# A change to a kernel

A Trainium2 kernel in Tile. Each change is traced through the code before it is run; then its result is given, and at the end why.

## The inputs

From the reference program:

~~~python
D_MODEL = 1024
BATCH = 1
SEQ = 1024
DEPTH = 1
MEM_LEN = 256
HEAD_DIM = 64
POOL_WINDOWS = (2, 4, 8, 16)
POOL_GROUPS = len(POOL_WINDOWS)
POOL_WIDTH = D_MODEL // 4
POOL_CH = POOL_WIDTH // POOL_GROUPS
SB_WIDTH = D_MODEL // 2
SB_HEADS = SB_WIDTH // HEAD_DIM
MEM_HEADS = 4
MEM_WIDTH = D_MODEL // 4
MEM_HEAD_DIM = MEM_WIDTH // MEM_HEADS
MIX_WIDTH = POOL_WIDTH + SB_WIDTH + MEM_WIDTH
IN_SPLITS = (POOL_WIDTH, POOL_WIDTH, SB_WIDTH, SB_WIDTH, SB_WIDTH, SB_WIDTH, MEM_WIDTH, MEM_WIDTH)
IN_WIDTH = sum(IN_SPLITS)
Q_BLOCK = 128
EPS = 1e-6
kernel_name = "hybrid_pool_stickbreak_memory_layer"
_drawn_inputs = setup_inputs
def setup_inputs(seed: int = 0) -> dict:
    key = jax.random.key(seed)
    ks = jax.random.split(key, 12)
    f32 = jnp.float32
    x = jax.random.normal(ks[0], (BATCH, SEQ, D_MODEL), f32)
    mem = jax.random.normal(ks[1], (BATCH, MEM_LEN, D_MODEL), f32)
    norm_g = 1.0 + 0.02 * jax.random.normal(ks[2], (DEPTH, D_MODEL), f32)
    w_in = jax.random.normal(ks[3], (DEPTH, D_MODEL, IN_WIDTH), f32) * D_MODEL ** -0.5
    pool_w = jax.random.normal(ks[4], (DEPTH, POOL_GROUPS, POOL_CH, POOL_CH), f32) * POOL_CH ** -0.5
    pool_scale = 1.0 + 0.1 * jax.random.normal(ks[5], (DEPTH, POOL_WIDTH), f32)
    mem_norm_g = 1.0 + 0.02 * jax.random.normal(ks[6], (DEPTH, D_MODEL), f32)
    w_mem_kv = jax.random.normal(ks[7], (DEPTH, D_MODEL, 2 * MEM_WIDTH), f32) * D_MODEL ** -0.5
    q_norm_g = 1.0 + 0.02 * jax.random.normal(ks[8], (DEPTH, MEM_HEAD_DIM), f32)
    k_norm_g = 1.0 + 0.02 * jax.random.normal(ks[9], (DEPTH, MEM_HEAD_DIM), f32)
    w_out = jax.random.normal(ks[10], (DEPTH, MIX_WIDTH, D_MODEL), f32) * MIX_WIDTH ** -0.5
    return {"x": x, "mem": mem, "norm_g": norm_g, "w_in": w_in, "pool_w": pool_w,
            "pool_scale": pool_scale, "mem_norm_g": mem_norm_g, "w_mem_kv": w_mem_kv,
            "q_norm_g": q_norm_g, "k_norm_g": k_norm_g, "w_out": w_out}
def setup_inputs(seed=0):
    import zlib
    import numpy as np
    out = dict(_drawn_inputs(seed))
    spreads = {}
    factors = {'norm_g': 5.183, 'mem_norm_g': 8.0, 'q_norm_g': 8.0, 'k_norm_g': 8.0}
    for name, (base, spread) in spreads.items():
        noise = np.random.default_rng([zlib.crc32(name.encode()), seed]).standard_normal(out[name].shape)
        drawn = base * np.exp(spread * noise) if base else spread * noise
        out[name] = __import__('jax').numpy.asarray(drawn.astype(out[name].dtype))
    for name, factor in factors.items():
        out[name] = (out[name] * factor).astype(out[name].dtype)
    return out
~~~

## The kernel

This version passes the check below.

~~~python
from contextlib import ExitStack
import concourse.bass as bass
import concourse.tile as tile
from concourse import mybir
from concourse.masks import make_identity
from concourse._compat import with_exitstack
F32 = mybir.dt.float32
F32R = mybir.dt.float32r
AF = mybir.ActivationFunctionType
ALU = mybir.AluOpType
AX = mybir.AxisListType
P = 128
S = 1024
D = 1024
KD = D // P
NT = S // P
M = 256
HD = 64
EPS = 1e-6
@with_exitstack
def layer_kernel(
    ctx: ExitStack,
    tc: tile.TileContext,
    x: bass.AP,
    mem: bass.AP,
    norm_g: bass.AP,
    w_in: bass.AP,
    pool_w: bass.AP,
    pool_scale: bass.AP,
    mem_norm_g: bass.AP,
    w_mem_kv: bass.AP,
    q_norm_g: bass.AP,
    k_norm_g: bass.AP,
    w_out: bass.AP,
    out: bass.AP,
):
    nc = tc.nc
    const = ctx.enter_context(tc.tile_pool(name="const", bufs=1))
    pool = ctx.enter_context(tc.tile_pool(name="pool", bufs=1))
    psum = ctx.enter_context(tc.tile_pool(name="psum", bufs=1, space=bass.MemoryType.PSUM))
    xv = x[0]
    outv = out[0]
    w_in_v = w_in[0].rearrange("(k p) e -> p k e", p=P)
    w_out_v = w_out[0].rearrange("(e p) d -> p e d", p=P)
    w_kv_v = w_mem_kv[0].rearrange("(k p) e -> p k e", p=P)
    def f(ap):
        return ap.bitcast(F32)
    def ps_pj(name):
        return psum.tile([P, 512], F32, tag="pj", name=name, bufs=2)
    def ps_z(name):
        return psum.tile([P, 1024], F32, tag="z", name=name, bufs=2)
    def ps_tr(name):
        return psum.tile([P, 512], F32, tag="tr", name=name, bufs=1)
    def ps_av(name):
        return psum.tile([P, 512], F32, tag="av", name=name, bufs=1)
    bufs = {"wr": 2, "wh": 2, "wl": 2, "be": 4}
    def slot(tag, name, dt=F32):
        return pool.tile([P, 1024], dt, tag=tag, name=name, bufs=bufs.get(tag, 1))
    def slot2(tag, name, dt=F32):
        return pool.tile([P, 2048], dt, tag=tag, name=name)
    ctx.enter_context(tc.manual_schedule(engines={mybir.EngineType.PE}))
    ident = const.tile([P, P], F32, name="ident")
    make_identity(nc, ident[:])
    grow = const.tile([20, P], F32, name="grow")
    nc.scalar.dma_start(grow[0:8, :], norm_g[0].rearrange("(k p) -> k p", p=P))
    nc.scalar.dma_start(grow[8:16, :], mem_norm_g[0].rearrange("(k p) -> k p", p=P))
    nc.scalar.dma_start(grow[16:18, :], pool_scale[0].rearrange("(k p) -> k p", p=P))
    for c in range(2):
        nc.scalar.dma_start(grow[18:19, c * HD : (c + 1) * HD], q_norm_g[0:1, :])
        nc.scalar.dma_start(grow[19:20, c * HD : (c + 1) * HD], k_norm_g[0:1, :])
    mhalf = const.tile([P, 16], F32, name="mhalf")
    nc.gpsimd.memset(mhalf[:], -0.5)
    diag = const.tile([P, 1024], F32, name="diag")
    nc.gpsimd.memset(diag[:], 0.0)
    nc.gpsimd.affine_select(
        out=diag[:, 895:1024],
        in_=diag[:, 895:1024],
        pattern=[[-1, P + 1]],
        compare_op=ALU.not_equal,
        fill=1.0,
        base=0,
        channel_multiplier=1,
    )
    bones = const.tile([P, 2], F32, name="bones")
    nc.gpsimd.memset(bones[:], 0.0)
    nc.gpsimd.memset(bones[0:HD, 0:1], 1.0)
    nc.gpsimd.memset(bones[HD:P, 1:2], 1.0)
    cnt = const.tile([P, 32], F32, name="cnt")
    for r in range(2):
        nc.gpsimd.iota(
            cnt[:, r * 16 : r * 16 + 16],
            pattern=[[1, 16]],
            base=1,
            channel_multiplier=0,
            allow_small_or_imprecise_dtypes=True,
        )
        for h in range(2):
            w = 2 << (2 * r + h)
            rows = slice(h * HD, (h + 1) * HD)
            nc.vector.tensor_scalar_min(cnt[rows, r * 16 : r * 16 + 16], cnt[rows, r * 16 : r * 16 + 16], float(w))
    nc.vector.reciprocal(cnt[:], cnt[:])
    gps = ps_tr("gps")
    nc.tensor.transpose(gps[:, 0:20], grow[:], ident[0:20, 0:20])
    gcol = const.tile([P, 24], F32, name="gcol")
    nc.vector.tensor_copy(gcol[:, 0:20], gps[:, 0:20])
    nc.vector.tensor_tensor(gcol[:, 20:21], gcol[:, 18:19], gcol[:, 19:20], op=ALU.mult)
    def rsqrt_cols(ss, n, inv, name):
        r = pool.tile([P, 16], F32, tag="rs", name=f"r_{name}", bufs=4)
        v = pool.tile([P, 16], F32, tag="rsv", name=f"v_{name}", bufs=2)
        t = pool.tile([P, 16], F32, tag="rst", name=f"t_{name}", bufs=2)
        nc.vector.tensor_scalar(v[:, :n], ss, inv, EPS, op0=ALU.mult, op1=ALU.add)
        nc.gpsimd.tensor_tensor(r[:, :n], v[:, :n], mhalf[:, :n], op=ALU.pow)
        nc.vector.tensor_tensor(t[:, :n], r[:, :n], r[:, :n], op=ALU.mult)
        nc.vector.tensor_tensor(t[:, :n], t[:, :n], v[:, :n], op=ALU.mult)
        nc.vector.tensor_scalar(t[:, :n], t[:, :n], -0.5, 1.5, op0=ALU.mult, op1=ALU.add)
        nc.vector.tensor_tensor(r[:, :n], r[:, :n], t[:, :n], op=ALU.mult)
        return r
    def norm_rows(t, name):
        sq = slot("be", f"sq_{name}")
        ss = pool.tile([P, 1], F32, tag="ss", name=f"ss_{name}", bufs=4)
        nc.scalar.activation(sq[:], t, AF.Square, accum_out=ss[:])
        r = rsqrt_cols(ss[:], 1, 1.0 / D, name)
        nc.vector.tensor_scalar_mul(t, t, r[:, 0:1])
    def load_raw(src, name):
        raw = slot("wr", f"wr_{name}")
        nc.sync.dma_start(raw[:], src)
        return raw
    def split_w(raw, name):
        wh = slot("wh", f"wh_{name}", dt=F32R)
        wl = slot("wl", f"wl_{name}", dt=F32R)
        nc.scalar.activation(wh[:], raw[:], AF.Copy)
        nc.gpsimd.tensor_tensor(wl[:], raw[:], f(wh[:]), op=ALU.subtract)
        return wh, wl
    def load_w(src, name):
        return split_w(load_raw(src, name), name)
    def run(steps):
        for _, fn in steps:
            fn()
    def weave(main, fill):
        total = sum(w for w, _ in main)
        whole = sum(c for c, _ in fill)
        done, gone, n = 0.0, 0.0, 0
        for w, fn in main:
            while n < len(fill) and done < whole * gone / total:
                done += fill[n][0]
                fill[n][1]()
                n += 1
            fn()
            gone += w
        run(fill[n:])
    KC = 0.645
    def unit_half(wt, name, th, evac):
        c = slice(th * 512, (th + 1) * 512)
        box = {}
        def step(k):
            if k == 0:
                box["p"] = ps_pj(f"u_{name}_{th}")
            wh, wl = wt()
            pt = box["p"]
            kc = slice(k * P, (k + 1) * P)
            nc.tensor.matmul(pt[:], wh[:, kc], hh[k][:, c], start=(k == 0), stop=False)
            nc.tensor.matmul(pt[:], wh[:, kc], hl[k][:, c], start=False, stop=False)
            nc.tensor.matmul(pt[:], wl[:, kc], hh[k][:, c], start=False, stop=(k == KD - 1))
            if k == KD - 1:
                evac(th, c, pt)
        return [(KC, lambda k=k: step(k)) for k in range(KD)]
    def lazy_w(e0, name):
        box = []
        def get():
            if not box:
                box.append(load_w(w_in_v[:, :, e0 : e0 + P], name))
            return box[0]
        return get
    def unit(e0, name, evac, late=None):
        wt = lazy_w(e0, name)
        a = unit_half(wt, name, 0, evac)
        b = unit_half(wt, name, 1, evac)
        if late is None:
            return a + b, []
        return a + b[:2] + late(0) + b[2:], late(1)
    def chain(units):
        steps, rest = [], []
        for a, late in units:
            steps += a[:2] + rest + a[2:]
            rest = late
        return steps + rest
    def q_evac(qa, qb, extra=None):
        def evac(th, c, pt):
            nc.scalar.activation(qa[0:HD, c], pt[0:HD, :], AF.Copy)
            nc.vector.tensor_tensor(qa[HD:P, c], pt[0:HD, :], f(qa[0:HD, c]), op=ALU.subtract)
            nc.scalar.activation(qb[HD:P, c], pt[HD:P, :], AF.Copy)
            nc.vector.tensor_tensor(qb[0:HD, c], pt[HD:P, :], f(qb[HD:P, c]), op=ALU.subtract)
            if extra is not None:
                extra(th, c, pt)
        return evac
    def k_evac(ka, kb, kl):
        def evac(th, c, pt):
            nc.scalar.activation(ka[0:HD, c], pt[0:HD, :], AF.Copy)
            nc.scalar.activation(kb[HD:P, c], pt[HD:P, :], AF.Copy)
            nc.vector.tensor_tensor(kl[0:HD, c], pt[0:HD, :], f(ka[0:HD, c]), op=ALU.subtract)
            nc.vector.tensor_tensor(kl[HD:P, c], pt[HD:P, :], f(kb[HD:P, c]), op=ALU.subtract)
            nc.sync.dma_start(f(ka[HD:P, c]), f(ka[0:HD, c]))
            nc.sync.dma_start(f(kb[0:HD, c]), f(kb[HD:P, c]))
        return evac
    def v_unit(e0, name, v):
        box = {}
        def evac(th, c, pt):
            vt = pool.tile([P, 512], F32, tag="vt", name=f"vt_{name}_{th}", bufs=1)
            nc.scalar.activation(vt[:], pt[:], AF.Copy)
            box[th] = vt
        def late(th):
            def fn():
                vt = box[th]
                tp = ps_tr(f"tv_{name}_{th}")
                for i in range(4):
                    nc.tensor.transpose(tp[:, i * P : (i + 1) * P], vt[:, i * P : (i + 1) * P], ident[:])
                b = slice(4 * th, 4 * th + 4)
                tpv = tp[:].rearrange("p (b h c) -> p b h c", b=4, h=2)
                nc.scalar.activation(v[:, b, :, 0:HD], tpv, AF.Copy)
                nc.vector.tensor_tensor(v[:, b, :, HD:P], tpv, f(v[:, b, :, 0:HD]), op=ALU.subtract)
            return [(0.43, fn)]
        return unit(e0, name, evac, late)
    def gate_unit(e0, name, g, y=None):
        def evac(th, c, pt):
            nc.scalar.activation(g[:, c], pt[:], AF.Sigmoid)
            nc.vector.tensor_tensor(g[:, c], pt[:], g[:, c], op=ALU.mult)
            if y is not None:
                nc.vector.tensor_tensor(y[:, c], y[:, c], g[:, c], op=ALU.mult)
        return unit(e0, name, evac)
    hh = [slot(f"hh{k}", f"hh{k}", dt=F32R) for k in range(KD)]
    hl = [slot(f"hl{k}", f"hl{k}", dt=F32R) for k in range(KD)]
    xtags = ["G0", "G1", "G2", "G3", "qa1", "qb1", "ka1", "kb1"]
    xt = [slot(xtags[i], f"x{i}") for i in range(NT)]
    mt = [slot(f"Y{i}", f"m{i}") for i in range(2)]
    for i in range(4):
        nc.sync.dma_start(xt[i][:], xv[i * P : (i + 1) * P, :])
    raw_mq = [load_raw(w_in_v[:, :, 2560 + pr * P : 2560 + (pr + 1) * P], f"mq{pr}") for pr in range(2)]
    for i in range(4, 8):
        nc.sync.dma_start(xt[i][:], xv[i * P : (i + 1) * P, :])
    for i in range(2):
        nc.sync.dma_start(mt[i][:], mem[0][i * P : (i + 1) * P, :])
    def h_norm(th):
        for i in range(4 * th, 4 * th + 4):
            norm_rows(xt[i][:], f"x{i}")
    def h_step(th, k):
        tp = ps_z(f"tx{th}_{k}")
        for i in range(4):
            nc.tensor.transpose(tp[:, i * P : (i + 1) * P], xt[4 * th + i][:, k * P : (k + 1) * P], ident[:])
        c = slice(th * 512, (th + 1) * 512)
        nc.scalar.activation(hh[k][:, c], tp[:, 0:512], AF.Identity, scale=gcol[:, k : k + 1])
        nc.vector.scalar_tensor_tensor(
            hl[k][:, c], tp[:, 0:512], gcol[:, k : k + 1], f(hh[k][:, c]), op0=ALU.mult, op1=ALU.subtract
        )
    mh = slot2("V0", "mh", dt=F32R)[:].rearrange("p (k m) -> p k m", k=KD)
    ml = slot2("V1", "ml", dt=F32R)[:].rearrange("p (k m) -> p k m", k=KD)
    def m_step(kk):
        tp = ps_z(f"tm{kk}")
        for j in range(2):
            for i in range(2):
                k = 2 * kk + j
                nc.tensor.transpose(tp[:, j * M + i * P : j * M + (i + 1) * P], mt[i][:, k * P : (k + 1) * P], ident[:])
        for j in range(2):
            k = 2 * kk + j
            nc.scalar.activation(mh[:, k, :], tp[:, j * M : (j + 1) * M], AF.Identity, scale=gcol[:, 8 + k : 9 + k])
            nc.vector.scalar_tensor_tensor(
                ml[:, k, :], tp[:, j * M : (j + 1) * M], gcol[:, 8 + k : 9 + k], f(mh[:, k, :]), op0=ALU.mult, op1=ALU.subtract
            )
    km, vm = [], []
    def kv_all():
        kvp = [ps_pj(f"kv{i}") for i in range(2)]
        for kk in range(KD // 2):
            wh, wl = load_w(w_kv_v[:, 2 * kk : 2 * kk + 2, :], f"kv{kk}")
            for j in range(2):
                k = 2 * kk + j
                wc = slice(j * 512, (j + 1) * 512)
                for i in range(2):
                    mc = slice(i * P, (i + 1) * P)
                    nc.tensor.matmul(kvp[i][:], mh[:, k, mc], wh[:, wc], start=(k == 0), stop=False)
                    nc.tensor.matmul(kvp[i][:], ml[:, k, mc], wh[:, wc], start=False, stop=False)
                    nc.tensor.matmul(kvp[i][:], mh[:, k, mc], wl[:, wc], start=False, stop=(k == KD - 1))
        vm.append(slot("kl1", "vm", dt=F32R)[:].rearrange("p (b h c) -> p b h c", b=2, h=4))
        kmn = [slot("be", f"kmn{i}")[:, 0:256].rearrange("p (h c) -> p h c", h=4) for i in range(2)]
        for i in range(2):
            kps = kvp[i][:, 0:256].rearrange("p (h c) -> p h c", h=4)
            vps = kvp[i][:, 256:512].rearrange("p (h c) -> p h c", h=4)
            sq = slot("be", f"sqk{i}")
            nc.scalar.activation(sq[:, 0:256], kvp[i][:, 0:256], AF.Square)
            ss = pool.tile([P, 4], F32, tag="ss4", name=f"ssk{i}", bufs=2)
            nc.vector.tensor_reduce(ss[:], sq[:, 0:256].rearrange("p (h c) -> p h c", h=4), axis=AX.X, op=ALU.add)
            r = rsqrt_cols(ss[:], 4, 1.0 / HD, f"k{i}")
            nc.vector.tensor_tensor(kmn[i], kps, r[:, 0:4, None].to_broadcast([P, 4, HD]), op=ALU.mult)
            nc.scalar.activation(vm[0][:, i, :, 0:HD], vps, AF.Copy)
            nc.vector.tensor_tensor(vm[0][:, i, :, HD:P], vps, f(vm[0][:, i, :, 0:HD]), op=ALU.subtract)
        return kmn
    def km_step(kmn, pr):
        kt = slot(("qa1", "qb1")[pr], f"km{pr}", dt=F32R)[:].rearrange("p (n m) -> p n m", n=4)
        tp = ps_z(f"tk{pr}")
        for i in range(2):
            nc.tensor.transpose(
                tp[:, i * P : (i + 1) * P], kmn[i][:, 2 * pr : 2 * pr + 2, :].rearrange("p h c -> p (h c)"), ident[:]
            )
        for h in range(2):
            rows = slice(h * HD, (h + 1) * HD)
            for o in range(2):
                orow = slice(o * HD, (o + 1) * HD)
                nc.scalar.activation(kt[orow, h, :], tp[rows, 0:M], AF.Identity, scale=gcol[rows, 20:21])
            nc.vector.scalar_tensor_tensor(
                kt[rows, 2, :], tp[rows, 0:M], gcol[rows, 20:21], f(kt[rows, h, :]), op0=ALU.mult, op1=ALU.subtract
            )
        km.append(kt)
    def a_t(blocks, name):
        w = sum(P * len(b) for b in blocks)
        tp = ps_tr(f"ta_{name}")
        o = 0
        for b in blocks:
            for src in b:
                nc.tensor.transpose(tp[:, o : o + P], src, ident[:])
                o += P
        ah = pool.tile([P, 512], F32R, tag="ah", name=f"ah_{name}", bufs=2)
        al = pool.tile([P, 512], F32R, tag="al", name=f"al_{name}", bufs=2)
        nc.scalar.activation(ah[:, :w], tp[:, :w], AF.Copy)
        nc.vector.tensor_tensor(al[:, :w], tp[:, :w], f(ah[:, :w]), op=ALU.subtract)
        return ah, al, [P * len(b) for b in blocks]
    def a_v(av, vs, at, first, last):
        ah, al, ws = at
        for part in (ah, al):
            o = 0
            for n, bw in enumerate(ws):
                nc.tensor.matmul(
                    av[:, 256 - bw : 256],
                    vs[n],
                    part[:, o : o + bw],
                    start=(first and part is ah and n == 0),
                    stop=(last and part is al and n == len(ws) - 1),
                )
                o += bw
    def av_out(av, h, name, ydst=None):
        rows = slice(h * HD, (h + 1) * HD)
        other = slice((1 - h) * HD, (2 - h) * HD)
        tmp = pool.tile([P, 256], F32, tag="avt", name=f"avt_{name}", bufs=2)
        nc.scalar.activation(tmp[rows, :], av[other, :], AF.Copy)
        ydst = tmp[rows, :] if ydst is None else ydst
        nc.vector.tensor_tensor(ydst, av[rows, :], tmp[rows, :], op=ALU.add)
        return ydst
    ssb = [pool.tile([P, 16], F32, tag="ssb", name=f"ssb{pr}", bufs=2) for pr in range(2)]
    sqq = {}
    qsc = []
    def mem_q(pr):
        qa = slot(f"G{2 * pr}", f"mqa{pr}", dt=F32R)
        qb = slot(f"G{2 * pr + 1}", f"mqb{pr}", dt=F32R)
        def extra(th, c, pt):
            sqq[pr, th] = slot("be", f"sqq{pr}_{th}")
            nc.scalar.activation(sqq[pr, th][:, 0:512], pt[:], AF.Square)
        return qa, qb, q_evac(qa, qb, extra)
    def mem_ss(pr, th):
        sq = sqq[pr, th]
        sp = ps_av(f"sp{pr}_{th}")
        for i in range(4):
            nc.tensor.matmul(sp[:, 2 * i : 2 * i + 2], sq[:, i * P : (i + 1) * P], bones[:], start=True, stop=True)
        nc.vector.tensor_copy(ssb[pr][:, 8 * th : 8 * th + 8], sp[:, 0:8])
    def mem_scale(pr):
        r = rsqrt_cols(ssb[pr][:], 16, 1.0 / HD, f"q{pr}")
        sc = pool.tile([P, 16], F32, tag="qsc", name=f"qsc{pr}", bufs=2)
        nc.vector.tensor_scalar_mul(sc[:], r[:], HD**-0.5)
        qsc.append(sc)
    def mem_main(mq, ys):
        items = [(pr, h, j) for pr in range(2) for h in range(2) for j in range(NT // 2)]
        box = {}
        def qk(it):
            pr, h, j = it
            q, sc = mq[pr][h], qsc[pr]
            rows = slice(h * HD, (h + 1) * HD)
            name = f"m{pr}_{h}_{j}"
            zp = ps_z(f"z_{name}")
            for i in range(2):
                tcol = slice((2 * j + i) * P, (2 * j + i + 1) * P)
                mc = slice(i * M, (i + 1) * M)
                nc.tensor.matmul(zp[:, mc], q[:, tcol], km[pr][:, h, :], start=True, stop=False)
                nc.tensor.matmul(zp[:, mc], q[rows, tcol], km[pr][rows, 2, :], start=False, stop=True)
            nb = pool.tile([P, 8], F32, tag="nb", name=f"nb_{name}", bufs=3)
            nc.vector.tensor_reduce(
                nb[:, 0:2], zp[:, 0:512].rearrange("p (i m) -> p i m", i=2), axis=AX.X, op=ALU.max
            )
            pt = slot("be", f"pe_{name}")
            for i in range(2):
                col = 2 * (2 * j + i) + h
                mc = slice(i * M, (i + 1) * M)
                nc.vector.tensor_scalar(
                    nb[:, 2 + i : 3 + i], nb[:, i : i + 1], sc[:, col : col + 1], -1.0, op0=ALU.mult, op1=ALU.mult
                )
                nc.scalar.activation(
                    pt[:, mc],
                    zp[:, mc],
                    AF.Exp,
                    bias=nb[:, 2 + i : 3 + i],
                    scale=sc[:, col : col + 1],
                    accum_out=nb[:, 4 + i : 5 + i],
                )
            nc.vector.reciprocal(nb[:, 6:8], nb[:, 4:6])
            for i in range(2):
                mc = slice(i * M, (i + 1) * M)
                nc.vector.tensor_scalar_mul(pt[:, mc], pt[:, mc], nb[:, 6 + i : 7 + i])
            box[it] = pt
        def tr(it):
            pr, h, j = it
            pt = box[it]
            blocks = [[pt[:, i * M + b * P : i * M + (b + 1) * P] for i in range(2)] for b in range(2)]
            box[it] = a_t(blocks, f"m{pr}_{h}_{j}")
        def av(it):
            pr, h, j = it
            name = f"m{pr}_{h}_{j}"
            if j % 2 == 0:
                box["av"] = ps_av(f"av_{name}")
            acc = box["av"][:, (j % 2) * 256 : (j % 2) * 256 + 256]
            a_v(acc, [vm[0][:, b, 2 * pr + h, :] for b in range(2)], box.pop(it), True, True)
            av_out(acc, h, name, ys[pr][h * HD : (h + 1) * HD, 2 * j * P : (2 * j + 2) * P])
        steps = []
        n = len(items)
        for s in range(n + 3):
            if s < n:
                steps.append((1.0, lambda it=items[s]: qk(it)))
            if 0 <= s - 2 < n:
                steps.append((1.0, lambda it=items[s - 2]: tr(it)))
            if 0 <= s - 3 < n:
                steps.append((1.0, lambda it=items[s - 3]: av(it)))
        return steps
    def sb_main(p, q, ks, v, g):
        ka, kb, kl = ks
        groups = [(j, h) for j in range(NT // 2) for h in range(2)]
        at = {}
        def qk(j, h, i):
            kh = (ka, kb)[h]
            rows = slice(h * HD, (h + 1) * HD)
            tb = 2 * j + i
            L = (tb + 1) * P
            name = f"{p}_{h}_{tb}"
            tcol = slice(tb * P, (tb + 1) * P)
            zp = ps_z(f"z_{name}")
            for s0 in range(0, L, 512):
                sc = slice(s0, min(s0 + 512, L))
                nc.tensor.matmul(zp[:, sc], q[h][:, tcol], kh[:, sc], start=True, stop=False)
                nc.tensor.matmul(zp[:, sc], q[h][rows, tcol], kl[rows, sc], start=False, stop=True)
            be = slot("be", f"be_{name}")
            nc.gpsimd.memset(be[:, L - 1 : L], 0.0)
            nc.scalar.activation(be[:, 0 : L - 1], zp[:, 0 : L - 1], AF.Sigmoid, scale=HD**-0.5)
            nc.scalar.activation(zp[:, 1:L], zp[:, 1:L], AF.Sigmoid, scale=-(HD**-0.5))
            dstop = 1024 - L - 1
            dsl = slice(1022, dstop if dstop >= 0 else None, -1)
            nc.vector.tensor_tensor_scan(
                zp[:, L - 1 : 0 : -1], zp[:, L - 1 : 0 : -1], diag[:, dsl], 0.0, op0=ALU.mult, op1=ALU.add
            )
            nc.vector.tensor_tensor(be[:, 0 : L - 1], be[:, 0 : L - 1], zp[:, 1:L], op=ALU.mult)
            at[j, h, i] = be
        def tr(j, h, b):
            s0, s1 = 2 * b * P, (2 * b + 1) * P
            t2 = [at[j, h, 0], at[j, h, 1]]
            one = [a[:, s0 : s0 + P] for a in t2]
            two = [a[:, s1 : s1 + P] for a in (t2 if b < j else t2[1:])]
            at[j, h, "t", b] = a_t([one, two], f"{p}_{h}_{j}_{b}")
        def av(j, h, b):
            if b == 0 and h == 0:
                at["av"] = ps_av(f"av_{p}_{h}_{j}")
            acc = at["av"][:, h * 256 : h * 256 + 256]
            a_v(acc, [v[:, 2 * b, h, :], v[:, 2 * b + 1, h, :]], at.pop((j, h, "t", b)), b == 0, b == j)
            if b == j:
                rows = slice(h * HD, (h + 1) * HD)
                tcols = slice(2 * j * P, (2 * j + 2) * P)
                y = av_out(acc, h, f"{p}_{h}_{j}")
                nc.vector.tensor_tensor(g[rows, tcols], g[rows, tcols], y, op=ALU.mult)
        def qk_step(j, h, i):
            return (0.3 + 2.5e-3 * (2 * j + i + 1) * P, lambda: qk(j, h, i))
        steps = [qk_step(0, 0, 0), qk_step(0, 0, 1)]
        pend = None
        for n, (j, h) in enumerate(groups):
            nxt = [qk_step(*groups[n + 1], i) for i in range(2)] if n + 1 < len(groups) else []
            for b in range(j + 1):
                if nxt:
                    steps.append(nxt.pop(0))
                steps.append((0.8, lambda j=j, h=h, b=b: tr(j, h, b)))
                if pend is not None:
                    steps.append((0.2, pend))
                pend = lambda j=j, h=h, b=b: av(j, h, b)
            steps += nxt
        steps.append((0.2, pend))
        return steps
    def pool_parts(r, g):
        u2 = slot2("V0", f"us{r}")
        u, s = u2[:, 0:1024], u2[:, 1024:2048]
        bw = pool.tile([P, P], F32, tag="pw", name=f"pw{r}")
        bwr = pool.tile([P, 2, P], F32R, tag="pwr", name=f"pwr{r}")
        def evac(th, c, pt):
            nc.scalar.activation(u[:, c], pt[:], AF.Copy)
            if th == 1:
                mix()
        def mix():
            nc.gpsimd.memset(bw[:], 0.0)
            for h in range(2):
                rows = slice(h * HD, (h + 1) * HD)
                nc.sync.dma_start(bw[rows, rows], pool_w[0, 2 * r + h])
            nc.scalar.activation(bwr[:, 0, :], bw[:], AF.Copy)
            nc.gpsimd.tensor_tensor(bwr[:, 1, :], bw[:], f(bwr[:, 0, :]), op=ALU.subtract)
            s2 = slot("qa0", f"ps2{r}")
            cur, n, step = u, 0, 1
            wmax = 2 << (2 * r + 1)
            while step < wmax:
                nxt = (s, s2)[n % 2]
                lo = HD if 2 * step == wmax else 0
                nc.vector.tensor_copy(nxt[:, 0:step], cur[:, 0:step])
                nc.vector.tensor_tensor(nxt[lo:P, step:], cur[lo:P, step:], cur[lo:P, : S - step], op=ALU.add)
                if lo:
                    nc.vector.tensor_copy(nxt[0:lo, step:], cur[0:lo, step:])
                cur = nxt
                step *= 2
                n += 1
            cn = cnt[:, r * 16 : r * 16 + 16]
            pd = (s, s2)[n % 2]
            nc.vector.tensor_tensor(pd[:, 0:16], cur[:, 0:16], cn, op=ALU.mult)
            nc.vector.tensor_tensor(pd[:, 0:16], pd[:, 0:16], u[:, 0:16], op=ALU.subtract)
            nc.vector.scalar_tensor_tensor(pd[:, 16:], cur[:, 16:], cn[:, 15:16], u[:, 16:], op0=ALU.mult, op1=ALU.subtract)
            ph = slot("qb0", f"ph{r}", dt=F32R)
            pl = slot("ka0", f"pl{r}", dt=F32R)
            nc.scalar.activation(ph[:], pd[:, 0:1024], AF.Copy)
            nc.gpsimd.tensor_tensor(pl[:], pd[:, 0:1024], f(ph[:]), op=ALU.subtract)
            box.extend([ph, pl])
        box = []
        def out_step(th):
            ph, pl = box
            c = slice(th * 512, (th + 1) * 512)
            pt = ps_pj(f"py{r}_{th}")
            nc.tensor.matmul(pt[:], bwr[:, 0, :], ph[:, c], start=True, stop=False)
            nc.tensor.matmul(pt[:], bwr[:, 0, :], pl[:, c], start=False, stop=False)
            nc.tensor.matmul(pt[:], bwr[:, 1, :], ph[:, c], start=False, stop=True)
            nc.vector.scalar_tensor_tensor(
                g[:, c], pt[:], gcol[:, 16 + r : 17 + r], g[:, c], op0=ALU.mult, op1=ALU.mult
            )
        return unit(r * P, f"pv{r}", evac), [(KC, lambda th=th: out_step(th)) for th in range(2)]
    h_norm(0)
    w_mq = [split_w(raw_mq[pr], f"mq{pr}") for pr in range(2)]
    for k in range(KD):
        h_step(0, k)
    h_norm(1)
    for i in range(2):
        norm_rows(mt[i][:], f"m{i}")
    mq = [mem_q(pr) for pr in range(2)]
    half = {
        (pr, th): unit_half(lambda pr=pr: w_mq[pr], f"mq{pr}", th, mq[pr][2]) for pr in range(2) for th in range(2)
    }
    first = half[0, 0] + half[1, 0]
    tsteps = [lambda k=k: h_step(1, k) for k in range(KD)]
    for n, (_, fn) in enumerate(first):
        fn()
        if n >= 8:
            tsteps[n - 8]()
    msteps = [lambda kk=kk: m_step(kk) for kk in range(KD // 2)]
    ss_at = {2: (0, 0), 4: (1, 0), 11: (0, 1)}
    for n, (_, fn) in enumerate(half[0, 1] + half[1, 1]):
        fn()
        if n in ss_at:
            mem_ss(*ss_at[n])
        if n >= 4 and n % 3 == 1 and msteps:
            msteps.pop(0)()
    for fn in msteps:
        fn()
    kmn = kv_all()
    mem_ss(1, 1)
    for pr in range(2):
        mem_scale(pr)
    y_mem = [slot(f"Y{pr}", f"y_mem{pr}") for pr in range(2)]
    gs = []
    def sb_units(p):
        b = p % 2
        q = [slot(f"q{c}{b}", f"q{c}_{p}", dt=F32R) for c in "ab"]
        ks = [slot(f"k{c}{b}", f"k{c}_{p}", dt=F32R) for c in "abl"]
        v = slot2(f"V{b}", f"V_{p}", dt=F32R)[:].rearrange("p (t h c) -> p t h c", t=NT, h=2)
        g = slot(f"G{p}", f"g{p}")
        gs.append(g)
        units = [
            unit(512 + p * P, f"q{p}", q_evac(*q)),
            unit(1024 + p * P, f"k{p}", k_evac(*ks)),
            v_unit(1536 + p * P, f"v{p}", v),
            gate_unit(2048 + p * P, f"g{p}", g),
        ]
        return (q, ks, v, g), units
    cur, units = sb_units(0)
    fill = chain(units[:3])
    run(fill[:4])
    km_step(kmn, 0)
    km_step(kmn, 1)
    run(fill[4:6])
    weave(mem_main(mq, y_mem), fill[6:])
    run(chain(units[3:]))
    for p in range(4):
        main = sb_main(p, *cur)
        if p < 3:
            cur, units = sb_units(p + 1)
            weave(main, chain(units))
        else:
            gp = [slot(t, f"gp{r}") for r, t in enumerate(("kb0", "kl0"))]
            gm = [slot("be", f"gm{pr}") for pr in range(2)]
            pv, po = zip(*[pool_parts(r, gp[r]) for r in range(2)])
            gpu = [gate_unit(256 + r * P, f"pg{r}", gp[r]) for r in range(2)]
            gmu = [gate_unit(2816 + pr * P, f"mg{pr}", gm[pr], y_mem[pr]) for pr in range(2)]
            fill = chain([pv[0], gpu[0]]) + po[0] + chain([pv[1], gpu[1], gmu[0]])
            weave(main, fill + po[1] + chain([gmu[1]]))
    mixed = gp + gs + y_mem
    order = [2, 3, 4, 0, 1, 5, 6, 7]
    wtags = [("V0",), ("qa0", "qb0"), ("V1",), ("qa1", "qb1"), ("ka1", "kb1"), ("kl1", "ka0"), None, None]
    wo = []
    for n in range(8):
        dh, n2 = divmod(n, 4)
        tags = wtags[n]
        if tags is None:
            wh, wl = slot("wh", f"woh{n}", dt=F32R)[:], slot("wl", f"wol{n}", dt=F32R)[:]
        elif len(tags) == 1:
            w2 = slot2(tags[0], f"wo{n}", dt=F32R)
            wh, wl = w2[:, 0:1024], w2[:, 1024:2048]
        else:
            wh, wl = slot(tags[0], f"woh{n}", dt=F32R)[:], slot(tags[1], f"wol{n}", dt=F32R)[:]
        raw = slot("wr", f"wor{n}")
        for j in range(2):
            e = order[2 * n2 + j]
            nc.sync.dma_start(raw[:, j * 512 : (j + 1) * 512], w_out_v[:, e, dh * 512 : (dh + 1) * 512])
        nc.scalar.activation(wh, raw[:], AF.Copy)
        nc.gpsimd.tensor_tensor(wl, raw[:], f(wh), op=ALU.subtract)
        wo.append((wh, wl))
    xh, xl = [], []
    for n, e in enumerate(order):
        h_ = slot(f"hh{n}", f"xh{e}", dt=F32R)
        l_ = slot(f"hl{n}", f"xl{e}", dt=F32R)
        nc.scalar.activation(h_[:], mixed[e][:], AF.Copy)
        nc.vector.tensor_tensor(l_[:], mixed[e][:], f(h_[:]), op=ALU.subtract)
        xh.append(h_)
        xl.append(l_)
    def out_mm(dh, t, n, op):
        tcol = slice(t * P, (t + 1) * P)
        wh, wl = wo[4 * dh + n // 2]
        wc = slice((n % 2) * 512, (n % 2 + 1) * 512)
        nc.tensor.matmul(op[:], xh[n][:, tcol], wh[:, wc], start=(n == 0), stop=False)
        nc.tensor.matmul(op[:], xh[n][:, tcol], wl[:, wc], start=False, stop=False)
        nc.tensor.matmul(op[:], xl[n][:, tcol], wh[:, wc], start=False, stop=(n == KD - 1))
    def out_done(dh, t, op):
        tcol = slice(t * P, (t + 1) * P)
        dc = slice(dh * 512, (dh + 1) * 512)
        xr = slot("be", f"xr{dh}_{t}")[:, 0:512]
        nc.sync.dma_start(xr, xv[tcol, dc])
        nc.vector.tensor_tensor(xr, op[:], xr, op=ALU.add)
        nc.sync.dma_start(outv[tcol, dc], xr)
    for dh in range(2):
        for t0 in range(0, NT, 2):
            ops = [ps_pj(f"o{dh}_{t0 + i}") for i in range(2)]
            if dh == 0 and t0 == 0:
                for n in range(KD):
                    for i in range(2):
                        out_mm(dh, t0 + i, n, ops[i])
                for i in range(2):
                    out_done(dh, t0 + i, ops[i])
            else:
                for i in range(2):
                    for n in range(KD):
                        out_mm(dh, t0 + i, n, ops[i])
                    out_done(dh, t0 + i, ops[i])
_INS = [
    "x", "mem", "norm_g", "w_in", "pool_w", "pool_scale", "mem_norm_g", "w_mem_kv", "q_norm_g", "k_norm_g", "w_out",
]
_OUTS = [((1, 1024, 1024), "float32")]
def kernel(**inputs):
    import numpy as _np
    import concourse.bacc as _bacc
    import concourse.tile as _tile
    from concourse import mybir as _mybir
    from concourse.bass_utils import run_bass_kernel_spmd as _run
    nc = _bacc.Bacc("TRN2", target_bir_lowering=False, num_devices=1)
    arrays, args = {}, []
    for name in _INS:
        a = _np.ascontiguousarray(inputs[name])
        arrays[f"in_{name}_dram"] = a
        args.append(nc.dram_tensor(f"in_{name}_dram", a.shape, _mybir.dt.from_np(a.dtype), kind="ExternalInput").ap())
    for i, (shape, dtype) in enumerate(_OUTS):
        dt = _mybir.dt.from_np(_np.dtype(dtype))
        args.append(nc.dram_tensor(f"out_{i}_dram", shape, dt, kind="ExternalOutput").ap())
    with _tile.TileContext(nc) as tc:
        layer_kernel(tc, *args)
    r = _run(nc, [arrays], core_ids=[0])
    return r.results[0]["out_0_dram"]
~~~

## The check

Each version is built for the chip and then run in the instruction-level simulator with its race detector on. The run must end, and the outputs must be finite and agree with the reference within bounds. A version can fail by a data race, a semaphore race, a deadlock, NaN or inf, wrong values, a read of memory that it has not written, or a refusal by the build. The simulator fills memory that was never written with NaN and refuses most reads of bytes that still belong to an earlier tile. Tile gives a tile its slot at its first write; tiles of one tag take their slots in the order in which the code first writes them, while other ready work may be reordered; a deadlock over slots is found when the kernel is built.

## Change 1, to the kernel above

~~~diff
--- before.py
+++ after.py
@@ -45,14 +45,9 @@
     w_kv_v = w_mem_kv[0].rearrange("(k p) e -> p k e", p=P)
     def f(ap):
         return ap.bitcast(F32)
-    def ps_pj(name):
-        return psum.tile([P, 512], F32, tag="pj", name=name, bufs=2)
-    def ps_z(name):
-        return psum.tile([P, 1024], F32, tag="z", name=name, bufs=2)
-    def ps_tr(name):
-        return psum.tile([P, 512], F32, tag="tr", name=name, bufs=1)
-    def ps_av(name):
-        return psum.tile([P, 512], F32, tag="av", name=name, bufs=1)
+    banks = {"pj": 2, "z": 3, "tr": 2, "av": 1}
+    def ps(tag, name):
+        return psum.tile([P, 512], F32, tag=tag, name=name, bufs=banks[tag])
     bufs = {"wr": 2, "wh": 2, "wl": 2, "be": 4}
     def slot(tag, name, dt=F32):
         return pool.tile([P, 1024], dt, tag=tag, name=name, bufs=bufs.get(tag, 1))
@@ -70,11 +65,11 @@
         nc.scalar.dma_start(grow[19:20, c * HD : (c + 1) * HD], k_norm_g[0:1, :])
     mhalf = const.tile([P, 16], F32, name="mhalf")
     nc.gpsimd.memset(mhalf[:], -0.5)
-    diag = const.tile([P, 1024], F32, name="diag")
+    diag = const.tile([P, 640], F32, name="diag")
     nc.gpsimd.memset(diag[:], 0.0)
     nc.gpsimd.affine_select(
-        out=diag[:, 895:1024],
-        in_=diag[:, 895:1024],
+        out=diag[:, 511:640],
+        in_=diag[:, 511:640],
         pattern=[[-1, P + 1]],
         compare_op=ALU.not_equal,
         fill=1.0,
@@ -99,7 +94,7 @@
             rows = slice(h * HD, (h + 1) * HD)
             nc.vector.tensor_scalar_min(cnt[rows, r * 16 : r * 16 + 16], cnt[rows, r * 16 : r * 16 + 16], float(w))
     nc.vector.reciprocal(cnt[:], cnt[:])
-    gps = ps_tr("gps")
+    gps = ps("tr", "gps")
     nc.tensor.transpose(gps[:, 0:20], grow[:], ident[0:20, 0:20])
     gcol = const.tile([P, 24], F32, name="gcol")
     nc.vector.tensor_copy(gcol[:, 0:20], gps[:, 0:20])
@@ -125,9 +120,9 @@
         raw = slot("wr", f"wr_{name}")
         nc.sync.dma_start(raw[:], src)
         return raw
-    def split_w(raw, name):
-        wh = slot("wh", f"wh_{name}", dt=F32R)
-        wl = slot("wl", f"wl_{name}", dt=F32R)
+    def split_w(raw, name, tags=("wh", "wl")):
+        wh = slot(tags[0], f"wh_{name}", dt=F32R)
+        wl = slot(tags[1], f"wl_{name}", dt=F32R)
         nc.scalar.activation(wh[:], raw[:], AF.Copy)
         nc.gpsimd.tensor_tensor(wl[:], raw[:], f(wh[:]), op=ALU.subtract)
         return wh, wl
@@ -154,7 +149,7 @@
         box = {}
         def step(k):
             if k == 0:
-                box["p"] = ps_pj(f"u_{name}_{th}")
+                box["p"] = ps("pj", f"u_{name}_{th}")
             wh, wl = wt()
             pt = box["p"]
             kc = slice(k * P, (k + 1) * P)
@@ -211,7 +206,7 @@
         def late(th):
             def fn():
                 vt = box[th]
-                tp = ps_tr(f"tv_{name}_{th}")
+                tp = ps("tr", f"tv_{name}_{th}")
                 for i in range(4):
                     nc.tensor.transpose(tp[:, i * P : (i + 1) * P], vt[:, i * P : (i + 1) * P], ident[:])
                 b = slice(4 * th, 4 * th + 4)
@@ -243,7 +238,7 @@
         for i in range(4 * th, 4 * th + 4):
             norm_rows(xt[i][:], f"x{i}")
     def h_step(th, k):
-        tp = ps_z(f"tx{th}_{k}")
+        tp = ps(("z", "tr")[k % 2], f"tx{th}_{k}")
         for i in range(4):
             nc.tensor.transpose(tp[:, i * P : (i + 1) * P], xt[4 * th + i][:, k * P : (k + 1) * P], ident[:])
         c = slice(th * 512, (th + 1) * 512)
@@ -254,7 +249,7 @@
     mh = slot2("V0", "mh", dt=F32R)[:].rearrange("p (k m) -> p k m", k=KD)
     ml = slot2("V1", "ml", dt=F32R)[:].rearrange("p (k m) -> p k m", k=KD)
     def m_step(kk):
-        tp = ps_z(f"tm{kk}")
+        tp = ps("z", f"tm{kk}")
         for j in range(2):
             for i in range(2):
                 k = 2 * kk + j
@@ -267,7 +262,7 @@
             )
     km, vm = [], []
     def kv_all():
-        kvp = [ps_pj(f"kv{i}") for i in range(2)]
+        kvp = [ps("tr", f"kv{i}") for i in range(2)]
         for kk in range(KD // 2):
             wh, wl = load_w(w_kv_v[:, 2 * kk : 2 * kk + 2, :], f"kv{kk}")
             for j in range(2):
@@ -294,7 +289,7 @@
         return kmn
     def km_step(kmn, pr):
         kt = slot(("qa1", "qb1")[pr], f"km{pr}", dt=F32R)[:].rearrange("p (n m) -> p n m", n=4)
-        tp = ps_z(f"tk{pr}")
+        tp = ps("z", f"tk{pr}")
         for i in range(2):
             nc.tensor.transpose(
                 tp[:, i * P : (i + 1) * P], kmn[i][:, 2 * pr : 2 * pr + 2, :].rearrange("p h c -> p (h c)"), ident[:]
@@ -310,7 +305,7 @@
         km.append(kt)
     def a_t(blocks, name):
         w = sum(P * len(b) for b in blocks)
-        tp = ps_tr(f"ta_{name}")
+        tp = ps("tr", f"ta_{name}")
         o = 0
         for b in blocks:
             for src in b:
@@ -354,7 +349,7 @@
         return qa, qb, q_evac(qa, qb, extra)
     def mem_ss(pr, th):
         sq = sqq[pr, th]
-        sp = ps_av(f"sp{pr}_{th}")
+        sp = ps("av", f"sp{pr}_{th}")
         for i in range(4):
             nc.tensor.matmul(sp[:, 2 * i : 2 * i + 2], sq[:, i * P : (i + 1) * P], bones[:], start=True, stop=True)
         nc.vector.tensor_copy(ssb[pr][:, 8 * th : 8 * th + 8], sp[:, 0:8])
@@ -371,7 +366,7 @@
             q, sc = mq[pr][h], qsc[pr]
             rows = slice(h * HD, (h + 1) * HD)
             name = f"m{pr}_{h}_{j}"
-            zp = ps_z(f"z_{name}")
+            zp = ps("z", f"z_{name}")
             for i in range(2):
                 tcol = slice((2 * j + i) * P, (2 * j + i + 1) * P)
                 mc = slice(i * M, (i + 1) * M)
@@ -399,7 +394,7 @@
             nc.vector.reciprocal(nb[:, 6:8], nb[:, 4:6])
             for i in range(2):
                 mc = slice(i * M, (i + 1) * M)
-                nc.vector.tensor_scalar_mul(pt[:, mc], pt[:, mc], nb[:, 6 + i : 7 + i])
+                nc.gpsimd.tensor_scalar_mul(pt[:, mc], pt[:, mc], nb[:, 6 + i : 7 + i])
             box[it] = pt
         def tr(it):
             pr, h, j = it
@@ -410,7 +405,7 @@
             pr, h, j = it
             name = f"m{pr}_{h}_{j}"
             if j % 2 == 0:
-                box["av"] = ps_av(f"av_{name}")
+                box["av"] = ps("av", f"av_{name}")
             acc = box["av"][:, (j % 2) * 256 : (j % 2) * 256 + 256]
             a_v(acc, [vm[0][:, b, 2 * pr + h, :] for b in range(2)], box.pop(it), True, True)
             av_out(acc, h, name, ys[pr][h * HD : (h + 1) * HD, 2 * j * P : (2 * j + 2) * P])
@@ -428,29 +423,35 @@
         ka, kb, kl = ks
         groups = [(j, h) for j in range(NT // 2) for h in range(2)]
         at = {}
-        def qk(j, h, i):
+        def qk(j, h, i, c):
             kh = (ka, kb)[h]
             rows = slice(h * HD, (h + 1) * HD)
             tb = 2 * j + i
             L = (tb + 1) * P
-            name = f"{p}_{h}_{tb}"
+            s0, top = c * 512, L > (c + 1) * 512
+            w = min(512, L - s0)
+            name = f"{p}_{h}_{tb}_{c}"
             tcol = slice(tb * P, (tb + 1) * P)
-            zp = ps_z(f"z_{name}")
-            for s0 in range(0, L, 512):
-                sc = slice(s0, min(s0 + 512, L))
-                nc.tensor.matmul(zp[:, sc], q[h][:, tcol], kh[:, sc], start=True, stop=False)
-                nc.tensor.matmul(zp[:, sc], q[h][rows, tcol], kl[rows, sc], start=False, stop=True)
-            be = slot("be", f"be_{name}")
-            nc.gpsimd.memset(be[:, L - 1 : L], 0.0)
-            nc.scalar.activation(be[:, 0 : L - 1], zp[:, 0 : L - 1], AF.Sigmoid, scale=HD**-0.5)
-            nc.scalar.activation(zp[:, 1:L], zp[:, 1:L], AF.Sigmoid, scale=-(HD**-0.5))
-            dstop = 1024 - L - 1
-            dsl = slice(1022, dstop if dstop >= 0 else None, -1)
-            nc.vector.tensor_tensor_scan(
-                zp[:, L - 1 : 0 : -1], zp[:, L - 1 : 0 : -1], diag[:, dsl], 0.0, op0=ALU.mult, op1=ALU.add
-            )
-            nc.vector.tensor_tensor(be[:, 0 : L - 1], be[:, 0 : L - 1], zp[:, 1:L], op=ALU.mult)
-            at[j, h, i] = be
+            zp = ps("z", f"z_{name}")
+            nc.tensor.matmul(zp[:, 0:w], q[h][:, tcol], kh[:, s0 : s0 + w], start=True, stop=False)
+            nc.tensor.matmul(zp[:, 0:w], q[h][rows, tcol], kl[rows, s0 : s0 + w], start=False, stop=True)
+            if not top:
+                at[j, h, i] = slot("be", f"be_{name}")
+                nc.gpsimd.memset(at[j, h, i][:, L - 1 : L], 0.0)
+            be = at[j, h, i]
+            wb = w if top else w - 1
+            lo = 1 if c == 0 else 0
+            nc.scalar.activation(be[:, s0 : s0 + wb], zp[:, 0:wb], AF.Sigmoid, scale=HD**-0.5)
+            nc.scalar.activation(zp[:, lo:w], zp[:, lo:w], AF.Sigmoid, scale=-(HD**-0.5))
+            rev = slice(w - 1, lo - 1 if lo else None, -1)
+            if top:
+                dg, init = diag[:, 510::-1], at[j, h, "c", i][:, 0:1]
+            else:
+                dg, init = diag[:, 638 : 638 - (w - lo) : -1], 0.0
+            nc.vector.tensor_tensor_scan(zp[:, rev], zp[:, rev], dg, init, op0=ALU.mult, op1=ALU.add)
+            at[j, h, "c", i] = zp
+            d = slice(s0 + lo - 1, s0 + w - 1)
+            nc.vector.tensor_tensor(be[:, d], be[:, d], zp[:, lo:w], op=ALU.mult)
         def tr(j, h, b):
             s0, s1 = 2 * b * P, (2 * b + 1) * P
             t2 = [at[j, h, 0], at[j, h, 1]]
@@ -459,7 +460,7 @@
             at[j, h, "t", b] = a_t([one, two], f"{p}_{h}_{j}_{b}")
         def av(j, h, b):
             if b == 0 and h == 0:
-                at["av"] = ps_av(f"av_{p}_{h}_{j}")
+                at["av"] = ps("av", f"av_{p}_{h}_{j}")
             acc = at["av"][:, h * 256 : h * 256 + 256]
             a_v(acc, [v[:, 2 * b, h, :], v[:, 2 * b + 1, h, :]], at.pop((j, h, "t", b)), b == 0, b == j)
             if b == j:
@@ -467,12 +468,18 @@
                 tcols = slice(2 * j * P, (2 * j + 2) * P)
                 y = av_out(acc, h, f"{p}_{h}_{j}")
                 nc.vector.tensor_tensor(g[rows, tcols], g[rows, tcols], y, op=ALU.mult)
-        def qk_step(j, h, i):
-            return (0.3 + 2.5e-3 * (2 * j + i + 1) * P, lambda: qk(j, h, i))
-        steps = [qk_step(0, 0, 0), qk_step(0, 0, 1)]
+        def qk_steps(j, h):
+            out = []
+            for i in range(2):
+                L = (2 * j + i + 1) * P
+                for c in range((L - 1) // 512, -1, -1):
+                    w = min(512, L - c * 512)
+                    out.append((0.3 + 2.2e-3 * w, lambda i=i, c=c: qk(j, h, i, c)))
+            return out
+        steps = qk_steps(0, 0)
         pend = None
         for n, (j, h) in enumerate(groups):
-            nxt = [qk_step(*groups[n + 1], i) for i in range(2)] if n + 1 < len(groups) else []
+            nxt = qk_steps(*groups[n + 1]) if n + 1 < len(groups) else []
             for b in range(j + 1):
                 if nxt:
                     steps.append(nxt.pop(0))
@@ -526,7 +533,7 @@
         def out_step(th):
             ph, pl = box
             c = slice(th * 512, (th + 1) * 512)
-            pt = ps_pj(f"py{r}_{th}")
+            pt = ps("pj", f"py{r}_{th}")
             nc.tensor.matmul(pt[:], bwr[:, 0, :], ph[:, c], start=True, stop=False)
             nc.tensor.matmul(pt[:], bwr[:, 0, :], pl[:, c], start=False, stop=False)
             nc.tensor.matmul(pt[:], bwr[:, 1, :], ph[:, c], start=False, stop=True)
@@ -535,7 +542,7 @@
             )
         return unit(r * P, f"pv{r}", evac), [(KC, lambda th=th: out_step(th)) for th in range(2)]
     h_norm(0)
-    w_mq = [split_w(raw_mq[pr], f"mq{pr}") for pr in range(2)]
+    w_mq = [split_w(raw_mq[pr], f"mq{pr}", (("qa0", "qb0"), ("ka0", "kb0"))[pr]) for pr in range(2)]
     for k in range(KD):
         h_step(0, k)
     h_norm(1)
@@ -583,11 +590,11 @@
         return (q, ks, v, g), units
     cur, units = sb_units(0)
     fill = chain(units[:3])
-    run(fill[:4])
+    run(fill[:8])
     km_step(kmn, 0)
     km_step(kmn, 1)
-    run(fill[4:6])
-    weave(mem_main(mq, y_mem), fill[6:])
+    run(fill[8:12])
+    weave(mem_main(mq, y_mem), fill[12:])
     run(chain(units[3:]))
     for p in range(4):
         main = sb_main(p, *cur)
@@ -647,7 +654,7 @@
         nc.sync.dma_start(outv[tcol, dc], xr)
     for dh in range(2):
         for t0 in range(0, NT, 2):
-            ops = [ps_pj(f"o{dh}_{t0 + i}") for i in range(2)]
+            ops = [ps("pj", f"o{dh}_{t0 + i}") for i in range(2)]
             if dh == 0 and t0 == 0:
                 for n in range(KD):
                     for i in range(2):
~~~

### Trace

1. Diff, in order.
 - `banks`/`ps`: PSUM tiles all become [P,512]; tags pj 2, z 3, tr 2, av 1.
 - `diag`: 640 columns, `affine_select` on 511:640.
 - `gps` and the unit halves: same tags through `ps`.
 - `split_w` takes `tags`; `w_mq` uses qa0/qb0 and ka0/kb0 instead of wh/wl.
 - `h_step`: alternates z and tr. `m_step`, `km_step`: z. `kv_all`: two tr tiles instead of pj.
 - `a_t`, `mem_ss`, `av`, `out_step`, output loop: renamed through `ps`.
 - `mem_main.qk`: the final scaling of `pt` moves from `nc.vector` to `nc.gpsimd`.
 - `sb_main.qk`: split by 512-column chunk `c`, high chunk first, with a carry between chunks.
 - `qk_steps`: one step per chunk; `nxt` may hold four entries.
 - `fill` cuts: 4/6 become 8/12.

2. PSUM space. Each tile is 512*4 = 2048 bytes, one bank. 2+3+2+1 = 8 banks, exactly the eight that the Trainium skill's page "PSUM — Partial Sum Buffer" gives per partition. SBUF: `diag` shrinks by 1536 bytes per partition, and qa0, qb0, ka0, kb0 are existing tags of the same [P,1024] size. Space holds.

3. Do the moved `w_mq` tiles collide with pair 0? `w_mq[0]` is first written in qa0/qb0 before `h_step`. Its last readers are the steps of `half[0, 1]`; those of `w_mq[1]` are in `half[1, 1]`. Tiles `qa_0`, `qb_0`, `ka_0`, `kb_0` are first written by evacuations of the later `fill` units. PE order puts the last readers of the old tiles before the matmuls that produce the new ones, so each single slot frees in order. No cycle.

4. Do `kvp` tiles in tr block anything? The odd `h_step` tiles in tr are evacuated first. `kv_all` then holds both tr slots through four `kk` trips. Within it PE issues only kv matmuls; `m_step` used z and was issued earlier. The evacuations (Square, `kmn`, `vm`) free both. The next tr users are the `a_t` of `mem_main` and the V transposes, both later. The pj slots serve `fill[:8]`, whose last step evacuates q half 0. `kmn` sits in two of four be slots until `km_step`, and q's evacuation takes no be slot. This ordering is satisfiable.

5. The GpSimd multiply: `pt` is a be tile in SBUF and `nb[:, 6 + i : 7 + i]` is an SBUF [P,1] operand; no PSUM operand is involved. `nb` is written by `nc.vector.reciprocal`, and Tile supplies the cross-engine wait. Legal.

6. `diag` geometry. The fill puts 1.0 where p - i = 0, so row p has its one at column 511+p, last at 638. A non-top scan begins at 638 and step m reads 638-m; the one is met at m = 127-p, zp column w-128+p, which is the query's own position. Longest non-top slice: w=512, lo=1, columns 638 down to 128, 511 elements, against `rev` from 511 to 1, also 511. Top: `diag[:, 510::-1]` has 511 zeros, and `rev` with w=512, lo=1 has 511. For c=1, L=1024: w=512, lo=0, slice stop 126, 512 elements against 512. Lengths agree.

7. Carry: for c=0 with top, `init` is column 0 of the c=1 tile. There lo=0, so `rev = slice(w-1, None, -1)` ends at column 0 and that column holds the state at key 512. It was produced by the earlier scan. The scan has one tensor input in PSUM and the pointer scalar in PSUM; the same PSUM page says pointer scalars do not count toward the one-tensor limit. With three z slots, holding c=1 while c=0 fills its own leaves a third. The carry is sound.

8. Who writes each byte of `be` before the multiply? First trip j=0, h=0, i=0: L=128, c=0, top false, w=128, wb=127, lo=1. Memset writes column 127; the activation writes `be[:, 0:127]`; d = slice(0, 127). All covered. For j=1, i=1: L=512, `(L-1)//512` = 0, one chunk, w=512, wb=511, d = slice(0, 511). Covered.

9. Middle trip j=2, i=0: L=640, `range(1, -1, -1)` gives c=1 then c=0. For c=1: s0=512, top = 640 > 1024 is false, w=128, wb=127, lo=0.
 - `at[j, h, i] = slot("be", ...)` makes a new tile; the memset writes column 639.
 - `nc.scalar.activation(be[:, s0 : s0 + wb], ...)` writes columns 512..638.
 - `d = slice(s0 + lo - 1, s0 + w - 1)` = slice(511, 639).
 - `tensor_tensor(be[:, d], be[:, d], zp[:, 0:128], mult)` reads columns 511..638.
 Is column 511 written in this tile by then? The only writer is the activation of c=0, `be[:, 0:512]`, which comes in a later step of the list. Tile keeps this read before that write, since the code traces it first. So column 511 is read while it still holds whatever the slot held earlier.

10. What does the slot hold? The four be slots served full-width `sq_x*` tiles (`sq[:]` over 1024 columns) in the norms, so the byte range belongs to an earlier tile. The slot's new owner has not written it. The simulator refuses such a read.

11. Later in the same tile: c=0 has top true, w=wb=512, and its activation overwrites columns 0..511 with plain sigmoid values; its d = slice(0, 511). Column 511 is never multiplied by the state at key 512. Even with the read tolerated, the attention weight of key 511 would be beta without its product, for every query block from 4 to 7. Last trip j=3, i=1: L=1024, c=1 has d = slice(511, 1023), the same column.

12. Slots in `sb_main`: two be tiles per group, two for the next, as `at[j, h, i]` is created only in the non-top chunk. For group (2,0), `nxt` has four entries, three popped beside the transposes and one appended after them. PE is never asked for a fourth z tile ahead of the work that frees one: the waiting chunks depend only on trs already placed before the following group. No deadlock shows.

13. Weighing: building and slot order appear to hold, and the carry, diag slices and GpSimd move close. The boundary column 511 is read at the first L=640 block of pair 0, on every schedule, before its writer. The wrong weight of step 11 would come only after that. The forecast is a refused read of bytes not written in this tile.

Verdict before the run: it reads memory that it has not written, or goes out of bounds (chance of passing: 3 in 100).

### Result

The version read memory that it had not written, or went out of bounds.

~~~text
RuntimeError: Attempt to read data for sbuf tensor be_0_0_4_1_1726 (id: 276) accessed memory that's potentially conflicting with
  - pe_m1_1_0_1244 (line 53, id: 214)
~~~

## Trying a fix

Step 9 found it: `be_0_0_4_1` is pair 0, head 0, tb 4, chunk 1, reading column 511. The bytes belong to `pe_m1_1_0`, not step 10's `sq_x*`. Step 11's lost factor needs curing too: chunk 0 must apply the carry.

~~~diff
--- before.py
+++ after.py
@@ -447,10 +447,12 @@
             if top:
                 dg, init = diag[:, 510::-1], at[j, h, "c", i][:, 0:1]
+                edge = slice(s0 + w - 1, s0 + w)
+                nc.vector.tensor_tensor(be[:, edge], be[:, edge], init, op=ALU.mult)
             else:
                 dg, init = diag[:, 638 : 638 - (w - lo) : -1], 0.0
             nc.vector.tensor_tensor_scan(zp[:, rev], zp[:, rev], dg, init, op0=ALU.mult, op1=ALU.add)
             at[j, h, "c", i] = zp
-            d = slice(s0 + lo - 1, s0 + w - 1)
-            nc.vector.tensor_tensor(be[:, d], be[:, d], zp[:, lo:w], op=ALU.mult)
+            d = slice(s0, s0 + w - 1)
+            nc.vector.tensor_tensor(be[:, d], be[:, d], zp[:, 1:w], op=ALU.mult)
         def tr(j, h, b):
             s0, s1 = 2 * b * P, (2 * b + 1) * P
~~~

Chunk 1 now multiplies only columns from 512 on, all written by its own activation. Chunk 0 writes 0..511, multiplies 511 by the carry and 0..510 by its own states, so each weight gets one product. The added multiply has one PSUM input and reads the carry before the scan that already needs it, so no slot is held longer. A fault hidden behind the first, in later pairs or in values, remains the risk; a pass is likely. Chance of passing: 87 in 100.

The patched version passed the check.

The run confirms that `be` is now read only after its bytes are written, and that the outputs agree with the reference; the patched version was not run on a chip. The patch cures the fault: chunk 1 no longer reads column 511, and chunk 0 multiplies it by the carry after its own Sigmoid has written it. It gives up no part of the change, and adds one single-column multiply per block with L above 512. By the code, that multiply could also stand after the scan, if it stays under `top`; that placement was not run.

## Why change 1 failed

The deciding rule is the check's own: most reads of bytes that still belong to an earlier tile are refused, and this `tensor_tensor` read is one of them. In the original kernel one activation covered `be[:, 0 : L - 1]` before the multiply, so no boundary column was left unwritten.

The second fault is one of values: a product stored before its operand's writer runs is overwritten. By the code's arithmetic a chip would be harmed too (not run), since the later Sigmoid leaves the bare value in that column and nothing multiplies it again.

The trace in hindsight. Step 9 decided it. Step 10 takes `sq_x*` as the slot's history, while the message reports another owner; its conclusion that the bytes belong to an earlier tile stands.

Step 12's count of three popped and one appended is that of the loop's trip at (2,0), where `nxt` holds the steps of (2,1); the four steps of (2,0) itself are placed in the trip at (1,1), two popped and two appended. Step 6 calls the 511-element slice the longest non-top slice, which is false: its own later case, c=1 at L=1024 with lo=0, is non-top and has 512 elements. The lengths still agree.

The patched version's pass settles, for the simulator, the doubts over bank count, slot order, `diag` slices, carry and the GpSimd multiply.

To carry over. When a row-wide operation is split into chunks and one operand is shifted against another, check at the chunk boundary who has written each column that is read across it in this tile before the read, and whether a later chunk overwrites the result.
